# A change to a kernel

A Trainium2 kernel in Tile. Each change is traced through the code before it is run; then its result is given, and at the end why.

## The inputs

From the reference program:

~~~python
D_MODEL = 1024
BATCH = 1
SEQ = 512
DEPTH = 1
D_FF = 2816
NORM_EPS = 1e-6
SSD_HEAD_DIM = 64
SSD_HEADS = D_MODEL // SSD_HEAD_DIM
SSD_WIDTH = SSD_HEADS * SSD_HEAD_DIM
SSD_GROUPS = 2
SSD_STATE = 128
SSD_CONV = 4
SSD_CHUNK = 128
ATT_QK_DIM = 64
ATT_V_DIM = 2 * ATT_QK_DIM
ATT_HEADS = D_MODEL // ATT_V_DIM
ATT_WIDTH = ATT_HEADS * ATT_V_DIM
ATT_BLOCK = 128
MIX_WIDTH = SSD_WIDTH + ATT_WIDTH
CONV_CH = SSD_WIDTH + 2 * SSD_GROUPS * SSD_STATE
QK_WIDTH = ATT_HEADS * 2 * ATT_QK_DIM
IN_SIZES = (SSD_WIDTH, CONV_CH, SSD_HEADS, QK_WIDTH, QK_WIDTH, ATT_WIDTH)
IN_WIDTH = SSD_WIDTH + CONV_CH + SSD_HEADS + 2 * QK_WIDTH + ATT_WIDTH
kernel_name = "hymba_ssd_diffattn_macaron"
_drawn_inputs = setup_inputs
def setup_inputs(seed: int = 0) -> dict:
    key = jax.random.key(seed)
    ks = jax.random.split(key, 24)
    f32 = jnp.float32
    def nrm(k, shape, scale):
        return jax.random.normal(k, shape, f32) * scale
    def gain(k, shape):
        return 1.0 + 0.02 * jax.random.normal(k, shape, f32)
    dt0 = jnp.exp(jax.random.uniform(ks[9], (DEPTH, SSD_HEADS), f32, math.log(1e-3), math.log(1e-1)))
    dt_bias = dt0 + jnp.log(-jnp.expm1(-dt0))
    return {
        "x": jax.random.normal(ks[0], (BATCH, SEQ, D_MODEL), f32),
        "ffn1_norm_w": gain(ks[1], (DEPTH, D_MODEL)),
        "ffn1_w_gate": nrm(ks[2], (DEPTH, D_MODEL, D_FF), D_MODEL ** -0.5),
        "ffn1_w_up": nrm(ks[3], (DEPTH, D_MODEL, D_FF), D_MODEL ** -0.5),
        "ffn1_w_down": nrm(ks[4], (DEPTH, D_FF, D_MODEL), D_FF ** -0.5),
        "mix_norm_w": gain(ks[5], (DEPTH, D_MODEL)),
        "w_in": nrm(ks[6], (DEPTH, D_MODEL, IN_WIDTH), D_MODEL ** -0.5),
        "conv_w": nrm(ks[7], (DEPTH, SSD_CONV, CONV_CH), SSD_CONV ** -0.5),
        "conv_b": nrm(ks[8], (DEPTH, CONV_CH), 0.02),
        "dt_bias": dt_bias,
        "a_log": jnp.log(jax.random.uniform(ks[10], (DEPTH, SSD_HEADS), f32, 1.0, 16.0)),
        "d_skip": gain(ks[11], (DEPTH, SSD_HEADS)),
        "ssd_norm_w": gain(ks[12], (DEPTH, SSD_WIDTH)),
        "q_norm_w": gain(ks[13], (DEPTH, ATT_QK_DIM)),
        "k_norm_w": gain(ks[14], (DEPTH, ATT_QK_DIM)),
        "lambda_q1": nrm(ks[15], (DEPTH, ATT_QK_DIM), 0.1),
        "lambda_k1": nrm(ks[16], (DEPTH, ATT_QK_DIM), 0.1),
        "lambda_q2": nrm(ks[17], (DEPTH, ATT_QK_DIM), 0.1),
        "lambda_k2": nrm(ks[18], (DEPTH, ATT_QK_DIM), 0.1),
        "attn_subln_w": gain(ks[19], (DEPTH, ATT_V_DIM)),
        "w_out": nrm(ks[20], (DEPTH, MIX_WIDTH, D_MODEL), MIX_WIDTH ** -0.5),
        "ffn2_norm_w": gain(ks[21], (DEPTH, D_MODEL)),
        "ffn2_w_gate": nrm(ks[22], (DEPTH, D_MODEL, D_FF), D_MODEL ** -0.5),
        "ffn2_w_up": nrm(ks[23], (DEPTH, D_MODEL, D_FF), D_MODEL ** -0.5),
        "ffn2_w_down": nrm(jax.random.fold_in(key, 99), (DEPTH, D_FF, D_MODEL), D_FF ** -0.5),
    }
def setup_inputs(seed=0):
    import zlib
    import numpy as np
    out = dict(_drawn_inputs(seed))
    spreads = {}
    factors = {'ffn1_norm_w': 4.838,
     'conv_b': 3.971,
     'd_skip': 6.116,
     'ssd_norm_w': 5.592,
     'q_norm_w': 6.53,
     'k_norm_w': 6.83,
     'lambda_k1': 3.233,
     'lambda_k2': 5.079,
     'attn_subln_w': 6.822,
     'ffn2_norm_w': 8.0}
    for name, (base, spread) in spreads.items():
        noise = np.random.default_rng([zlib.crc32(name.encode()), seed]).standard_normal(out[name].shape)
        drawn = base * np.exp(spread * noise) if base else spread * noise
        out[name] = __import__('jax').numpy.asarray(drawn.astype(out[name].dtype))
    for name, factor in factors.items():
        out[name] = (out[name] * factor).astype(out[name].dtype)
    return out
~~~

## The kernel

This version passes the check below. Parts that the changes do not touch are left out, as marked.

~~~python
from contextlib import ExitStack
import concourse.bass as bass
import concourse.tile as tile
from concourse import mybir
from concourse.masks import make_identity
from concourse._compat import with_exitstack
F32 = mybir.dt.float32
F32R = mybir.dt.float32r
BF16 = mybir.dt.bfloat16
I32 = mybir.dt.int32
AF = mybir.ActivationFunctionType
ALU = mybir.AluOpType
AX = mybir.AxisListType.X
PSUM = bass.MemoryType.PSUM
DRAM = bass.MemoryType.DRAM
P = 128
T = 512
NB = T // P
KD = 8
NF = 22
EPS = 1e-6
PARTS1 = (6, 6, 6, 4)
PARTS2 = (4, 6, 6, 6)
LAMBDA_INIT = 0.2
EARLY1, EARLY2 = 0, 2
WARM = 11
C_N1, C_NM, C_N2, C_CW, C_CB, C_SUB = 0, 8, 16, 24, 72, 84
NCOL = 85
R_DTB, R_AL, R_DS, R_SN, R_QW, R_KW, R_LQ1, R_LK1, R_LQ2, R_LK2 = (
    0, 16, 32, 48, 1072, 1136, 1200, 1264, 1328, 1392)
NROW = 1456
@with_exitstack
def hymba_layer(ctx: ExitStack, tc: tile.TileContext, xT, gu1, dn1, wxbc, wdt, wz, wv, wqk,
                wo, gu2, dn2, cols, rows, out):
    nc = tc.nc
    V, S, G, PE = nc.vector, nc.scalar, nc.gpsimd, nc.tensor
    const = ctx.enter_context(tc.tile_pool(name="const", bufs=1))
    wpool = ctx.enter_context(tc.tile_pool(name="wpool", bufs=4))
    dram = ctx.enter_context(tc.tile_pool(name="dram", bufs=1, space=DRAM))
    pspool = ctx.enter_context(tc.tile_pool(name="psum", bufs=8, space=PSUM))
    def pM(name, dt=F32):
        return pspool.tile([P, T], dt, tag="P", name=name)
# ... lines 43 to 59 left out
    def ffn_pieces(gu, dn, parts, early):
        lst = []
        for kind, a, b in ffn_plan(parts, early):
            if kind == "std":
                lst.append(("plain", gu[a, b], 1024))
            elif kind == "seven":
                lst.append(("seven", gu[a, b], gu[a + 1, b]))
            else:
                f, n = sum(parts[:a]), parts[a]
                lst.append(("plain", dn[b, :, f * P:(f + n) * P], n * P))
        return lst
# ... lines 71 to 84 left out
    pool_hi = [False]
    def load_raw(src, n):
        raw = wpool.tile([P, 1024], F32, tag="raw", name="raw", bufs=3)
        nc.sync.dma_start(raw[:, :n], src)
        return raw
    def split_part(raw, hi, lo, a, b):
        if pool_hi[0]:
            G.tensor_scalar(hi[:, a:b], raw[:, a:b], 1.0, 1.0, op0=ALU.mult, op1=ALU.mult)
        else:
            S.copy(hi[:, a:b], raw[:, a:b])
        V.tensor_sub(lo[:, a:b], raw[:, a:b], hi[:, a:b].bitcast(F32))
    def hi_lo():
        return wpool.tile([P, 1024], F32R, tag="whi", name="whi"), wpool.tile([P, 1024], F32R, tag="wlo", name="wlo")
    def split_w(raw, n):
        hi, lo = hi_lo()
        split_part(raw, hi, lo, 0, n)
        return hi, lo
    def prep(upto):
        while len(ready) < min(upto, len(pieces)):
            i = len(ready)
            if pieces[i][0] == "plain":
                _, src, n = pieces[i]
                ready.append(split_w(load_raw(src, n), n))
                continue
            r1, r2 = load_raw(pieces[i][1], 1024), load_raw(pieces[i][2], 1024)
            b11, b21, b12, b22 = r1[:, :512], r1[:, 512:], r2[:, :512], r2[:, 512:]
            n = scratch["n"]
            t = scratch["t"][:, n % 2] if n > 1 else scratch["hp"].tile([P, 2048], F32, tag="hp", name="tw0")
            scratch["n"] += 1
            t1, t3, t2, t4 = (t[:, q * 512:(q + 1) * 512] for q in range(4))
            V.tensor_sub(t1, b12, b11)
            V.tensor_sub(t3, b22, b12)
            V.tensor_sub(t2, b22, t1)
            V.tensor_sub(t4, t2, b21)
            ready.append([split_w(r1, 1024), split_w(t[:, :1024], 1024), split_w(t[:, 1024:], 1024),
                          split_w(b22, 512)])
    def piece(ahead=2):
        i = taken[0]
        taken[0] += 1
        prep(i + 1 + ahead)
        return ready[i]
    def blk(w, k, width=P):
        return w[:, k * width:(k + 1) * width]
    def mm3(ps, w, k, xh, xl, start, stop):
        hi, lo = blk(w[0], k), blk(w[1], k)
        PE.matmul(ps, lhsT=hi, rhs=xh, start=start, stop=False)
        PE.matmul(ps, lhsT=hi, rhs=xl, start=False, stop=False)
        PE.matmul(ps, lhsT=lo, rhs=xh, start=False, stop=stop)
    xpool_cm = tc.tile_pool(name="x1", bufs=1, side="right")
    xpool = xpool_cm.__enter__()
    x1 = [xpool.tile([P, T], F32, name=f"x1_{d}") for d in range(KD)]
    zeros = const.tile([P, T], BF16, name="zeros")
# ... lines 137 to 139 left out
        PE.matmul(warm, lhsT=zeros[:, :P], rhs=zeros, start=i == 0, stop=i == WARM - 1)
    col = const.tile([P, NCOL], F32, name="col")
    ident = const.tile([P, P], F32, name="ident")
    make_identity(nc, ident)
    identr = const.tile([P, P], F32R, name="identr")
    S.copy(identr, ident)
    identb = const.tile([P, P], BF16, name="identb")
    V.tensor_copy(identb, ident)
    ones = const.tile([P, P], F32, name="ones")
    G.memset(ones, 1.0)
    triu = const.tile([P, P], F32, name="triu")
    G.memset(triu, 1.0)
    G.affine_select(triu, triu, pattern=[[1, P]], compare_op=ALU.is_ge, fill=0.0, base=0,
                    channel_multiplier=-1)
    cmask = const.tile([P, P], BF16, name="cmask")
    G.memset(cmask, 0.0)
    G.affine_select(cmask, cmask, pattern=[[-1, P]], compare_op=ALU.is_ge, fill=-1e30, base=0,
                    channel_multiplier=1)
    epst = const.tile([P, 1], F32, name="epst")
    G.memset(epst, EPS)
    tiny = ctx.enter_context(tc.tile_pool(name="tiny", bufs=2))
    xn_cm = tc.tile_pool(name="xn", bufs=1)
    xnpool = xn_cm.__enter__()
    def rsqrt(dst, v, shape, tag):
        y = tiny.tile(shape, F32, tag=f"rs_y{tag}", name="rs_y")
        t = tiny.tile(shape, F32, tag=f"rs_t{tag}", name="rs_t")
        ti = t.bitcast(I32)
        V.tensor_scalar(ti, v.bitcast(I32), 1, None, op0=ALU.arith_shift_right)
        V.tensor_scalar(y.bitcast(I32), ti, -1, 0x5F3759DF, op0=ALU.mult, op1=ALU.add)
        for it in range(3):
            V.tensor_mul(t, y, y)
            V.scalar_tensor_tensor(t, t, -0.5, v, op0=ALU.mult, op1=ALU.mult)
            V.scalar_tensor_tensor(dst if it == 2 else y, t, 1.5, y, op0=ALU.add, op1=ALU.mult)
    class Normed:
        def __init__(self, pool, sqp, wcol, name):
            self.sqp, self.pool = sqp, pool
            self.xh = pool.tile([P, KD, T], F32R, tag="xnh", name=f"xh{name}")
            self.xl = pool.tile([P, KD, T], F32R, tag="xnl", name=f"xl{name}")
            self.wcol, self.name = wcol, name
            self.acc = const.tile([P, T], F32, tag="nacc", name=f"acc{name}")
            self.rbc = const.tile([P, T], F32, tag="rbc", name=f"rbc{name}")
        def add(self, d, x):
            self.split(d, x)
            self.square(d, x)
        def split(self, d, x):
            w = col[:, self.wcol + d:self.wcol + d + 1]
            S.activation(self.xh[:, d, :], x, AF.Copy, scale=w)
            V.scalar_tensor_tensor(self.xl[:, d, :], x, w, self.xh[:, d, :].bitcast(F32),
                                   op0=ALU.mult, op1=ALU.subtract)
        def square(self, d, x):
            if d == 0:
                S.activation(self.acc, x, AF.Square)
            else:
                first = self.name == "1"
                sq = pP("sq") if first else self.sqp.tile([P, T], F32, tag="sq", name="sq", bufs=1)
                S.activation(sq, x, AF.Square)
                (V if first else G).tensor_add(self.acc, sq, self.acc)
        def finish(self):
# ... lines 198 to 200 left out
            self.v = tiny.tile([P, NB], F32, tag="nv", name=f"v{self.name}")
            V.tensor_scalar(self.v, ps[:, :NB], 1.0 / 1024, EPS, op0=ALU.mult, op1=ALU.add)
            self.r = tiny.tile([P, NB], F32, tag="nr", name=f"r{self.name}")
# ... lines 204 to 216 left out
    pool_hi[0] = True
    for i in range(2):
        first.append(wpool.tile([P, 1024], F32, tag="raw", name="raw", bufs=3))
# ... lines 220 to 229 left out
    pool_hi[0] = False
    prep(4)
    def ffn(xn, x, done, name, parts, early):
        sp_cm = tc.tile_pool(name=f"str{name}", bufs=1)
        hp_cm = tc.tile_pool(name=f"ffn{name}", bufs=5)
        sp, hp = sp_cm.__enter__(), hp_cm.__enter__()
        ah = sp.tile([P, 4, 7, 256], F32R, name=f"ah{name}")
        al = sp.tile([P, 4, 7, 256], F32R, name=f"al{name}")
        def operands(i):
            tx = hp.tile([P, 8, 256], F32, tag="hp", name="tx")
            for k, at in ((i, 6), (i + 4, 0)):
                c = xn.wcol + k
                V.scalar_tensor_tensor(tx[:, at:at + 2, :].rearrange("p a b -> p (a b)"), x[k], col[:, c:c + 1],
                                       xn.rbc, op0=ALU.mult, op1=ALU.mult)
            V.tensor_add(tx[:, 2], tx[:, 7], tx[:, 1])
            V.tensor_sub(tx[:, 3], tx[:, 2], tx[:, 6])
            V.tensor_sub(tx[:, 4], tx[:, 6], tx[:, 7])
            V.tensor_sub(tx[:, 5], tx[:, 0], tx[:, 3])
            S.copy(ah[:, i], tx[:, 0:7])
            V.tensor_sub(al[:, i], tx[:, 0:7], ah[:, i].bitcast(F32))
        def h_pair(g, u):
            h = hp.tile([P, 2, 2, T], F32R, tag="hp", name="h")
            S.activation(g, g, AF.Silu)
            V.tensor_mul(u, u, g)
            S.copy(h[:, 0], u)
            V.tensor_sub(h[:, 1], u, h[:, 0].bitcast(F32))
            return h
        def product(ps, a, w, off):
            for i in range(4):
                hi, lo = (z[:, off + i * P:off + (i + 1) * P] for z in w)
                PE.matmul(ps, lhsT=hi, rhs=ah[:, i, a], start=i == 0, stop=False)
                PE.matmul(ps, lhsT=hi, rhs=al[:, i, a], start=False, stop=False)
                PE.matmul(ps, lhsT=lo, rhs=ah[:, i, a], start=False, stop=i == 3)
# ... lines 263 to 284 left out
        def down(pi, d):
            n = parts[pi]
            w = piece()
            ps = pP(f"dn{name}_{pi}_{d}")
            for k in range(n):
                h = hs[pi][k // 2]
                mm3(ps, w, k, h[:, 0, k % 2], h[:, 1, k % 2], k == 0, k == n - 1)
            V.scalar_tensor_tensor(x[d], ps, 0.5, x[d], op0=ALU.mult, op1=ALU.add)
            if pi == len(parts) - 1:
                done(d)
        def std(f, g):
# ... lines 296 to 312 left out
            if f % 2 and g:
                gu0 = hp.tile([P, 2, 2, T], F32, tag="hp", name="gu0")
# ... lines 315 to 318 left out
        scratch["t"] = xn.pool.tile([P, 2, 2048], F32, tag="xnh", name=f"tw{name}")
        scratch["n"], scratch["hp"] = 0, hp
        tmp = xn.pool.tile([P, 4, 1024], F32, tag="xnl", name=f"cw{name}")
# ... lines 322 to 337 left out
    xsave = dram.tile([KD, P, T], F32, name="xsave")
    nm = [None]
    def done1(d):
        if d == 0:
            nm[0] = Normed(xnpool, xpool, C_NM, "m")
        nm[0].add(d, x1[d])
        G.dma_start(xsave[d], x1[d])
    ffn(n1, x1, done1, "1", PARTS1, EARLY1)
    nm = nm[0]
    xpool_cm.__exit__(None, None, None)
    mix_cm = tc.tile_pool(name="mix", bufs=1)
    mix = mix_cm.__enter__()
    row = mix.tile([P, NROW], F32, name="row")
    nc.sync.dma_start(row, rows.partition_broadcast(P))
    vhl = [[mix.tile([P, NB, 256], F32R, tag=f"v{z}{g}", name=f"v{z}{g}") for z in "hl"] for g in range(4)]
    lam = const.tile([P, 1], F32, name="lam")
    wqk_row = const.tile([P, P], F32, name="wqk_row")
    arow = const.tile([P, 16], F32, name="arow")
    def small_consts():
        pr = tiny.tile([P, 2, 64], F32, tag="lamp", name="lamp")
        V.tensor_mul(pr[:, 0, :], row[:, R_LQ1:R_LQ1 + 64], row[:, R_LK1:R_LK1 + 64])
        V.tensor_mul(pr[:, 1, :], row[:, R_LQ2:R_LQ2 + 64], row[:, R_LK2:R_LK2 + 64])
        sm = tiny.tile([P, 2], F32, tag="lams", name="lams")
        V.tensor_reduce(sm, pr, axis=AX, op=ALU.add)
        S.activation(sm, sm, AF.Exp)
        V.tensor_sub(lam, sm[:, 0:1], sm[:, 1:2])
        V.tensor_scalar(lam, lam, LAMBDA_INIT, None, op0=ALU.add)
        for t in range(2):
            V.scalar_tensor_tensor(wqk_row[:, t * 64:(t + 1) * 64], row[:, R_QW:R_QW + 64], 0.125,
                                   row[:, R_KW:R_KW + 64], op0=ALU.mult, op1=ALU.mult)
        S.activation(arow, row[:, R_AL:R_AL + 16], AF.Exp)
        V.tensor_scalar(arow, arow, -1.0, None, op0=ALU.mult)
    ssd_cm = tc.tile_pool(name="ssd", bufs=1)
    ssd = ssd_cm.__enter__()
    xs = ssd.tile([P, NB, 1024], F32, name="xs")
    sz = ssd.tile([P, NB, 1024], F32, name="sz")
    bT = ssd.tile([P, 2, T], F32, name="bT")
    cT = ssd.tile([P, 2, T], F32, name="cT")
    btok = ssd.tile([P, NB, 2, P], F32, name="btok")
    dts = ssd.tile([P, NB, 16], F32, name="dts")
    acs = ssd.tile([P, NB, 16], F32, name="acs")
    ea = ssd.tile([P, NB, 16], F32, name="ea")
    dsd = ssd.tile([P, NB, 16], F32, name="dsd")
    cdec = ssd.tile([P, NB, 16], F32, name="cdec")
    acs_d = dram.tile([64, P], F32, name="acs_d")
    ysave = dram.tile([P, KD, NB, P], F32, name="ysave")
    cv_cm = tc.tile_pool(name="conv", bufs=2)
    cv = cv_cm.__enter__()
    def conv_tile(t, ps):
        u = cv.tile([P, T + 3], F32, tag="u", name="u")
        G.memset(u[:, 0:3], 0.0)
        V.tensor_mul(u[:, 3:], ps, nm.rbc)
        a = cv.tile([P, T], F32, tag="a", name="a")
        def cw(i):
            c = C_CW + t * 4 + i
            return col[:, c:c + 1]
# ... lines 394 to 398 left out
        else:
            dst = cv.tile([P, T], F32, tag="xst", name="xst")
        S.activation(dst, a, AF.Silu)
        return dst
    def conv_tr(t, dst):
        if t < 10:
            pt = pM(f"xt{t}")
            for j in range(NB):
                PE.transpose(blk(pt, j), dst[:, j * P:(j + 1) * P], ident)
            o = xs[:, :, t * P:(t + 1) * P] if t < 8 else btok[:, :, t - 8, :]
            S.copy(o, pt.rearrange("p (a b) -> p a b", a=NB))
    def dt_proj():
        w = piece()
        ws = cv.tile([P, KD, 48], F32R, tag="dtw", name="dtw", bufs=1)
# ... lines 413 to 415 left out
        ps = pM("psdt")
# ... lines 417 to 422 left out
        raw = cv.tile([48, T], F32, tag="dtr", name="dtr", bufs=1)
        S.copy(raw, ps[:48, :])
        pt = pM("psdtT")
# ... lines 426 to 428 left out
    def dt_finish(pt):
        sh = [P, NB, 16]
        def tt(name):
            return tiny.tile(sh, F32, tag=name, name=name, bufs=1)
        x = tt("dtx")
        pv = pt[:, :192].rearrange("p (a b) -> p a b", a=NB)
        S.copy(x, pv[:, :, 32:48])
        V.tensor_tensor(x, pv[:, :, 0:16], x, op=ALU.add)
        V.tensor_tensor(x, x, nm.r.unsqueeze(2).to_broadcast(sh), op=ALU.mult)
# ... lines 438 to 440 left out
        S.activation(u, u, AF.Exp, scale=-1.0)
        s = tt("dt_s")
        V.tensor_scalar(s, u, 2.0, None, op0=ALU.add)
# ... lines 444 to 451 left out
        V.scalar_tensor_tensor(p, p, 2.0, s, op0=ALU.add, op1=ALU.mult)
        V.scalar_tensor_tensor(dts, x, 0.0, p, op0=ALU.max, op1=ALU.add)
# ... lines 454 to 466 left out
        at = cv.tile([64, P], F32, tag="acsT", name="acsT", bufs=1)
# ... lines 468 to 475 left out
        ps = [pP(f"xbc{n}{i}") for i in range(2)]
# ... lines 477 to 494 left out
        for t, dst in pend:
# ... lines 496 to 500 left out
    hr = const.tile([P, NB], F32, name="hr")
    V.tensor_scalar(hr, nm.r, 0.5, None, op0=ALU.mult)
    e2 = const.tile([P, NB], F32, name="e2")
    V.tensor_scalar(e2, nm.v, EPS, None, op0=ALU.mult)
    def tok_proj(name, cb, ahead=2):
        ws = [piece(ahead), piece(ahead)]
        for half in range(2):
            ps = pJ(f"{name}_{half}")
            psv = ps.rearrange("p (b c) -> p b c", c=256)
            for jj in range(2):
                j = half * 2 + jj
                o = psv[:, jj, :]
                for k in range(KD):
                    w = ws[k // 4]
                    hi, lo = blk(w[0], k % 4, 256), blk(w[1], k % 4, 256)
                    xh, xl = nm.xh[:, k, j * P:(j + 1) * P], nm.xl[:, k, j * P:(j + 1) * P]
                    PE.matmul(o, lhsT=xh, rhs=hi, start=k == 0, stop=False)
                    PE.matmul(o, lhsT=xh, rhs=lo, start=False, stop=False)
                    PE.matmul(o, lhsT=xl, rhs=hi, start=False, stop=k == KD - 1)
                if jj == 1:
                    cb(half, psv)
                yield
    state = ssd.tile([P, 2, T], F32, name="state")
    sview = lambda a: a.rearrange("p (a b) -> p a b", b=64)
    def z_group(g):
        def cb(half, ps):
            for jj in range(2):
                j = half * 2 + jj
                zr = sz[:, j, g * 256:(g + 1) * 256]
                th = sb.tile([P, 256], F32, tag="th", name="th")
                S.activation(th, ps[:, jj, :], AF.Tanh, scale=hr[:, j:j + 1])
                S.activation(zr, ps[:, jj, :], AF.Copy, scale=hr[:, j:j + 1])
                V.scalar_tensor_tensor(zr, th, 1.0, zr, op0=ALU.add, op1=ALU.mult)
        return tok_proj(f"z{g}", cb)
    def v_group(g):
        def cb(half, ps):
            for jj in range(2):
                j = half * 2 + jj
                h, lo = (z[:, j, :] for z in vhl[g])
                S.activation(h, ps[:, jj, :], AF.Copy, scale=nm.r[:, j:j + 1])
                V.scalar_tensor_tensor(lo, ps[:, jj, :], nm.r[:, j:j + 1],
                                       h.bitcast(F32), op0=ALU.mult, op1=ALU.subtract)
        return tok_proj(f"v{g}", cb)
    ssq = [ssd.tile([P, NB], F32, name=f"ssq{g}") for g in range(2)]
    def ssd_a(c, g):
        hs = slice(g * 8, g * 8 + 8)
        sh = [P, 8, 64]
        cs = slice(c * P, (c + 1) * P)
        ab = sb.tile([P, 8, P], F32, tag="ab", name="ab", bufs=3)
        nc.sync.dma_start(ab, acs_d[c * 16 + g * 8:c * 16 + g * 8 + 8, :].partition_broadcast(P))
        pcb = pM(f"cb{c}{g}")
        PE.matmul(pcb[:, :P], lhsT=bT[:, g, cs], rhs=cT[:, g, cs], start=True, stop=True)
        cbm = sb.tile([P, P], F32, tag="cbm", name="cbm")
        V.tensor_mul(cbm, pcb[:, :P], triu)
        for h in range(8):
            S.activation(ab[:, h, :], ab[:, h, :], AF.Relu, bias=acs[:, c, g * 8 + h:g * 8 + h + 1], scale=-1.0)
        S.activation(ab, ab, AF.Exp, scale=-1.0)
        xg = sview(xs[:, c, g * 512:(g + 1) * 512])
        xdt = sb.tile(sh, F32, tag="xdt", name="xdt")
        V.tensor_tensor(xdt, xg, dts[:, c, hs].unsqueeze(2).to_broadcast(sh), op=ALU.mult)
        V.tensor_tensor(ab, ab, cbm.unsqueeze(1).to_broadcast([P, 8, P]), op=ALU.mult)
        xdd = None
        if c < NB - 1:
            xdd = sb.tile(sh, F32, tag="xdd", name="xdd", bufs=1)
            V.tensor_tensor(xdd, xdt, dsd[:, c, hs].unsqueeze(2).to_broadcast(sh), op=ALU.mult)
        y = sb.tile(sh, F32, tag="y", name="y")
        for h in range(8):
            S.activation(y[:, h, :], xg[:, h, :], AF.Copy, scale=row[:, R_DS + g * 8 + h:R_DS + g * 8 + h + 1])
        return ab, xdt, xdd, y
    pds = {}
    def ssd_o(c, g, m, xdt, xdd, y):
# ... lines 572 to 575 left out
        if c > 0:
            PE.matmul(pd[1], lhsT=cT[:, g, cs], rhs=state[:, g, :], start=True, stop=True)
            yo = sb.tile(sh, F32, tag="yo", name="yo", bufs=1)
# ... lines 579 to 589 left out
    def ssd_d(c, g, m, xdt, xdd, y):
        pd = pds.pop((c, g))
        for h in range(8):
            PE.matmul(pd[0][:, h * 64:(h + 1) * 64], lhsT=m[:, h, :], rhs=xdt[:, h, :], start=True, stop=True)
        V.tensor_tensor(y, sview(pd[0]), y, op=ALU.add)
        zt = sview(sz[:, c, g * 512:(g + 1) * 512])
        V.tensor_mul(zt, zt, y)
        S.activation(y, zt, AF.Square, accum_out=ssq[g][:, c:c + 1])
    def ssd_n(g):
        ss = tiny.tile([P, NB], F32, tag="ss", name=f"ss{g}")
        V.tensor_scalar(ss, ssq[g], 1.0 / 512, EPS, op0=ALU.mult, op1=ALU.add)
        rr = tiny.tile([P, NB], F32, tag="ssr", name="ssr")
        rsqrt(rr, ss, [P, NB], "s")
        sl = slice(g * 512, (g + 1) * 512)
        for c in range(NB):
            V.scalar_tensor_tensor(sz[:, c, sl], sz[:, c, sl], rr[:, c:c + 1], row[:, R_SN + g * 512:R_SN + (g + 1) * 512],
                                   op0=ALU.mult, op1=ALU.mult)
    def ssd_c(c, g):
        yt = sb.tile([P, 4, P], F32, tag="yt", name="yt")
        pt = pM(f"yt{c}{g}")
        for i in range(4):
            PE.transpose(blk(pt, i), sz[:, c, g * 512 + i * P:g * 512 + (i + 1) * P], ident)
        S.copy(yt.rearrange("p a b -> p (a b)"), pt)
        nc.sync.dma_start(ysave[:, g * 4:g * 4 + 4, c, :], yt)
    steps = [(c, g) for g in range(2) for c in range(NB)]
    units = [z_group(0), z_group(1), v_group(0), z_group(2), z_group(3), v_group(1), v_group(2), v_group(3)]
    def unit(n=1):
        while n and units:
            try:
                next(units[0])
                n -= 1
            except StopIteration:
                units.pop(0)
    unit()
    for t, dst in last_conv:
        conv_tr(t, dst)
    cv_cm.__exit__(None, None, None)
    sb_cm = tc.tile_pool(name="ssdb", bufs=2)
# ... lines 628 to 631 left out
    for n, s in enumerate(steps):
# ... lines 633 to 640 left out
        if n in (5, 6):
            for c in (0, 1) if n == 5 else (2, 3):
                ssd_c(c, 0)
        unit()
    unit(32)
    def last_ssd():
        for c in range(NB):
            ssd_c(c, 1)
    def rsqrt_act(dst, v, shape):
        y = tiny.tile(shape, F32, tag="ra_y", name="ra_y")
        t = tiny.tile(shape, F32, tag="ra_t", name="ra_t")
        S.activation(y, v, AF.Ln)
        S.activation(y, y, AF.Exp, scale=-0.5)
        V.tensor_mul(t, y, y)
        V.scalar_tensor_tensor(t, t, -0.5, v, op0=ALU.mult, op1=ALU.mult)
        V.scalar_tensor_tensor(dst, t, 1.5, y, op0=ALU.add, op1=ALU.mult)
    sub = const.tile([P, 1], F32, name="sub")
    V.tensor_scalar(sub, col[:, C_SUB:C_SUB + 1], 1.0 - LAMBDA_INIT, None, op0=ALU.mult)
    def qk_half(h, half, ps):
        sq = at.tile([P, 2, 256], F32, tag="sq", name="sqk")
        S.activation(sq, ps, AF.Square)
        ss = tiny.tile([P, 2, 4], F32, tag="qss", name="qss")
        V.tensor_reduce(ss, sq.rearrange("p a (b c) -> p a b c", c=64), axis=AX, op=ALU.add)
        V.scalar_tensor_tensor(ss, ss, 1.0 / 64, e2[:, 2 * half:2 * half + 2].unsqueeze(2).to_broadcast([P, 2, 4]),
                               op0=ALU.mult, op1=ALU.add)
        rs = tiny.tile([P, 2, 4], F32, tag="qrs", name="qrs", bufs=6)
        rsqrt_act(rs, ss, [P, 2, 4])
        qf = at.tile([P, 2, P], F32, tag="qf", name="qf")
        V.tensor_tensor(qf, ps[:, :, 0:P], wqk_row.unsqueeze(1).to_broadcast([P, 2, P]), op=ALU.mult)
        kf = at.tile([P, 2, 2, 64], F32, tag="kf", name="kf")
        V.tensor_tensor(kf, ps[:, :, P:].rearrange("p a (b c) -> p a b c", c=64),
                        rs[:, :, 2:4].unsqueeze(3).to_broadcast([P, 2, 2, 64]), op=ALU.mult)
        qf = qf.rearrange("p a (b c) -> p (a b) c", c=64)
        kf = kf.rearrange("p a b c -> p (a b) c")
        qs = at.tile([P, 4, 2, 64], F32R, tag="qs", name="qs", bufs=3)
        kh = at.tile([P, 4, 2, 64], F32R, tag="kh", name="kh", bufs=3)
        kl = at.tile([P, 4, 2, 64], F32R, tag="kl", name="kl", bufs=3)
        S.copy(qs[:, :, 0, :], qf)
        G.tensor_sub(qs[:, :, 1, :], qf, qs[:, :, 0, :].bitcast(F32))
        kd = kf.unsqueeze(2).to_broadcast([P, 4, 2, 64])
        S.copy(kh, kd)
        G.tensor_tensor(kl, kd, kh.bitcast(F32), op=ALU.subtract)
        qk[h].append((rs, qs, kh, kl))
    qk = {}
    def qk_proj(h):
        qk[h] = []
        return tok_proj(f"qk{h}", lambda half, ps: qk_half(h, half, ps), 0 if h else 2)
    qkT = {}
    def qk_tr(h):
        res = []
        for t in range(2):
            for si, tag in enumerate(("qT", "khT", "klT")):
                pt = pM(f"{tag}{h}{t}", F32R)
                for j in range(NB):
                    s = qk[h][j // 2][1 + si]
                    PE.transpose(blk(pt, j), s[:, (j % 2) * 2 + t].rearrange("p a b -> p (a b)"), identr)
                d = at.tile([P, T], F32R, tag=f"{tag}{t}", name=tag)
                if si == 2:
                    V.tensor_copy(d, pt.bitcast(F32))
                else:
                    S.copy(d, pt.bitcast(F32))
                res.append(d)
        qkT[h] = res
    sm = {}
    def att_s(h, i):
        K = (i + 1) * P
        kc = max(K, 256)
        if i < 2:
            ps2 = pM(f"sc{h}{i}").rearrange("p (a b) -> p a b", a=2)
            ps = [ps2[:, t] for t in range(2)]
        else:
            ps = [pM(f"sc{h}{i}{t}") for t in range(2)]
        for t in range(2):
            qT, khT, klT = qkT[h][3 * t:3 * t + 3]
            PE.matmul(ps[t][:, :kc], lhsT=blk(qT, i), rhs=khT[:, :kc], start=True, stop=False)
            PE.matmul(ps[t][:, :kc], lhsT=blk(qT, i), rhs=klT[:, :kc], start=False, stop=False)
            PE.matmul(ps[t][:, i * P:K], lhsT=identb, rhs=cmask, start=False, stop=True)
        rs = qk[h][i // 2][0][:, i % 2, :]
        nmx = tiny.tile([P, 2], F32, tag="nmx", name="nmx")
        if i < 2:
            V.tensor_reduce(nmx, ps2[:, :, :K], axis=AX, op=ALU.max, negate=True)
        else:
            for t in range(2):
                V.tensor_reduce(nmx[:, t:t + 1], ps[t][:, :K], axis=AX, op=ALU.max, negate=True)
        V.tensor_mul(nmx, nmx, rs[:, 0:2])
        pe = at.tile([P, 2, T], F32, tag="pe", name="pe", bufs=3)
        l = tiny.tile([P, 2], F32, tag="l", name="l")
        for t in range(2):
            S.activation(pe[:, t, :K], ps[t][:, :K], AF.Exp, bias=nmx[:, t:t + 1], scale=rs[:, t:t + 1],
                         accum_out=l[:, t:t + 1])
        V.reciprocal(l, l)
        V.scalar_tensor_tensor(l[:, 1:2], l[:, 1:2], -1.0, lam, op0=ALU.mult, op1=ALU.mult)
        G.tensor_scalar(pe[:, 0, :K], pe[:, 0, :K], l[:, 0:1], 1.0, op0=ALU.mult, op1=ALU.mult)
        V.scalar_tensor_tensor(pe[:, 0, :K], pe[:, 1, :K], l[:, 1:2], pe[:, 0, :K], op0=ALU.mult, op1=ALU.add)
        sm[h, i] = pe
    def att_t(h, i):
        K = (i + 1) * P
        pe = sm[h, i]
        pt = pM(f"at{h}{i}")
        for kb in range(i + 1):
            PE.transpose(blk(pt, kb), pe[:, 0, kb * P:(kb + 1) * P], ident)
        pv = pt[:, :K].rearrange("p (a b) -> p a b", b=P)
        dh = atH[:, 0:i + 1, i * P:(i + 1) * P]
        S.copy(dh, pv)
        V.tensor_tensor(atL[:, 0:i + 1, i * P:(i + 1) * P], pv, dh.bitcast(F32), op=ALU.subtract)
    osqs = {}
    def att_av(h):
        po = pM(f"o{h}")
        vh, vl = (z[:, :, h % 2 * P:(h % 2 + 1) * P] for z in vhl[h // 2])
        for kb in range(NB):
            n0 = min(kb * P, 256)
            st = dict(lhsT=vh[:, kb, :])
            PE.matmul(po[:, n0:], rhs=atH[:, kb, n0:], start=kb == 0, stop=False, **st)
            PE.matmul(po[:, n0:], rhs=atL[:, kb, n0:], start=False, stop=False, **st)
            PE.matmul(po[:, n0:], lhsT=vl[:, kb, :], rhs=atH[:, kb, n0:], start=False,
                      stop=kb == NB - 1)
        osq = at.tile([P, T], F32, tag="osq", name="osq")
        S.activation(osq, po, AF.Square)
        S.activation(oT[:, h, :], po, AF.Copy, scale=sub[:, 0:1])
        osqs[h] = osq
    def att_n(h):
        osq = osqs[h]
        pm = pM(f"om{h}")
        PE.matmul(pm, lhsT=ones, rhs=osq, start=True, stop=True)
        y0 = osq
        v = at.tile([P, T], F32, tag="ov", name="ov")
        S.activation(v, pm, AF.Identity, scale=1.0 / 128, bias=epst)
        S.activation(y0, v, AF.Ln)
        S.activation(y0, y0, AF.Exp, scale=-0.5)
        o = oT[:, h, :]
        G.tensor_mul(o, o, y0)
        S.activation(y0, y0, AF.Square)
        G.tensor_mul(v, v, y0)
        G.tensor_scalar(v, v, -0.5, 1.5, op0=ALU.mult, op1=ALU.add)
        G.tensor_mul(o, o, v)
    yhl = []
    def y_split():
        yh = xnpool.tile([P, KD, T], F32R, tag="xnh", name="yh")
        yl = xnpool.tile([P, KD, T], F32R, tag="xnl", name="yl")
        for t in range(0, KD, 2):
            yt = wpool.tile([P, 1024], F32, tag="raw", name="yt", bufs=3)
            nc.sync.dma_start(yt, ysave[:, t:t + 2].rearrange("p a b c -> p (a b c)"))
            h = yh[:, t:t + 2, :].rearrange("p a b -> p (a b)")
            G.tensor_scalar(h, yt, 1.0, 1.0, op0=ALU.mult, op1=ALU.mult)
            V.tensor_sub(yl[:, t:t + 2, :].rearrange("p a b -> p (a b)"), yt, h.bitcast(F32))
        yhl.extend((yh, yl))
    wo_ps = {}
    ohl = {}
    def o_split(h):
        g = h // 2
        if g not in ohl:
            ohl[g] = [mix.tile([P, 2, T], F32R, tag=f"v{z}{g}", name=f"o{z}{g}") for z in "hl"]
        oh, ol = (z[:, h % 2, :] for z in ohl[g])
        S.copy(oh, oT[:, h, :])
        V.tensor_sub(ol, oT[:, h, :], oh.bitcast(F32))
    def y_part(d):
        w = piece()
        for k in range(KD):
            mm3(wo_ps[d], w, k, yhl[0][:, k, :], yhl[1][:, k, :], k == 0, False)
            if k == 3:
                yield
        yield
    def o_part(d, k0, k1):
        w = piece()
        for k in range(k0, k1):
            oh, ol = (z[:, k % 2, :] for z in ohl[k // 2])
            mm3(wo_ps[d], w, k - k0, oh, ol, False, k == KD - 1)
        yield
    def wo_fill(d):
        return [y_part(d), y_part(d + 1), o_part(d, 0, 4), o_part(d + 1, 0, 4)]
    fillers = []
    def fill():
        while fillers:
            try:
                next(fillers[0])
                return
            except StopIteration:
                fillers.pop(0)
    f0 = qk_proj(0)
    next(f0)
    last_ssd()
    sb_cm.__exit__(None, None, None)
    ssd_cm.__exit__(None, None, None)
    at_cm = tc.tile_pool(name="att", bufs=1)
    at = at_cm.__enter__()
    tc.keep_in_program_order(S.preload_act_table_set("natural_log_exp_and_others"))
    oT = at.tile([P, KD, T], F32, tag="oT", name="oT")
    atH = at.tile([P, NB, T], F32R, name="atH")
    atL = at.tile([P, NB, T], F32R, name="atL")
    G.memset(atH[:, 3, 256:384].bitcast(F32), 0.0)
    G.memset(atL[:, 3, 256:384].bitcast(F32), 0.0)
    for _ in f0:
        pass
    fillers += [qk_proj(h) for h in range(1, 8)]
    fill()
    fill()
    pool_hi[0] = True
    for h in range(8):
        qk_tr(h)
        fill()
        if h > 0:
            att_t(h - 1, 2)
            att_t(h - 1, 3)
        att_s(h, 0)
        att_s(h, 1)
        if h > 0:
            att_av(h - 1)
            if h % 2 == 0:
                o_split(h - 2)
        prep(taken[0] + 1)
        fill()
        if h == 6:
            pool_hi[0] = False
# ... lines 854 to 856 left out
        att_t(h, 0)
        att_s(h, 2)
        if h > 0:
            att_n(h - 1)
            if h % 2 == 0:
                o_split(h - 1)
        prep(taken[0] + 2)
        fill()
        att_t(h, 1)
        att_s(h, 3)
        if h == 7:
            wo_ps[2], wo_ps[3] = pM("wo2"), pM("wo3")
            fillers += wo_fill(2)
        fill()
    fill()
    att_t(7, 2)
    fill()
    att_t(7, 3)
    fill()
    att_av(7)
    o_split(6)
    fill()
    wo_ps[4], wo_ps[5] = pJ("wo4"), pJ("wo5")
    fillers += wo_fill(4)
    att_n(7)
    while fillers:
        fill()
    o_split(7)
    at_cm.__exit__(None, None, None)
    x2pool = ctx.enter_context(tc.tile_pool(name="x2", bufs=1, side="right"))
    x2 = [x2pool.tile([P, T], F32, name=f"x2_{d}") for d in range(KD)]
# ... lines 888 to 890 left out
    def wo_done(d):
        V.tensor_tensor(x2[d], wo_ps[d], x2[d], op=ALU.add)
        n2.add(d, x2[d])
    for d in range(6):
# ... lines 895 to 905 left out
    def done2(d):
        nc.sync.dma_start(out[d], x2[d])
    ffn(n2, x2, done2, "2", PARTS2, EARLY2)
def kernel(**inputs):
# ... lines 910 to 913 left out
    def c(v):
        return np.ascontiguousarray(v)
    arrays = {}
    arrays["xT"] = c(a["x"][0].T.reshape(KD, P, T))
    def stat(w):
        k, n = w.shape[0] // P, w.shape[1] // P
        return c(w.reshape(k, P, n, P).transpose(2, 1, 0, 3))
    def ffn(i):
        g, u, d = (a[f"ffn{i}_w_{s}"][0] for s in ("gate", "up", "down"))
        gu = c(np.stack([stat(g), stat(u)], 1).reshape(NF, 2, P, 1024))
        return gu, stat(d).reshape(KD, P, NF * P)
# ... lines 925 to 929 left out
    def mov(m):
        g = m.shape[1] // 256
        return c(m.reshape(2, 4, P, g, 256).transpose(3, 0, 2, 1, 4).reshape(g, 2, P, 1024))
# ... lines 933 to 937 left out
    def cl(v):
        return v.reshape(-1, P).T
# ... lines 940 to 947 left out
    args = [nc.dram_tensor(f"in_{n}", v.shape, mybir.dt.from_np(v.dtype), kind="ExternalInput").ap()
            for n, v in arrays.items()]
    args.append(nc.dram_tensor("out_x", (KD, P, T), F32, kind="ExternalOutput").ap())
# ... lines 951 to 956 left out
~~~

## The check

Each version is built for the chip and then run in the instruction-level simulator with its race detector on. The run must end, and the outputs must be finite and agree with the reference within bounds. A version can fail by a data race, a semaphore race, a deadlock, NaN or inf, wrong values, a read of memory that it has not written, or a refusal by the build. The simulator fills memory that was never written with NaN and refuses most reads of bytes that still belong to an earlier tile. Tile gives a tile its slot at its first write; tiles of one tag take their slots in the order in which the code first writes them, while other ready work may be reordered; a deadlock over slots is found when the kernel is built. The race detector takes semaphore waits and drains, with what follows from them, as order. Queue order serves between TensorE's matmuls and transposes, except in the row-tile case below; on another engine it does not order a compute instruction's write after an earlier compute instruction's read, whatever the distance. It also counts as data races, when nothing orders them, two engines on one PSUM bank and 32-partition quadrant, reads included; two matmuls from different row tiles of one tiling mode into one bank and quadrant; and two Pool instructions in which different Q7 cores both read or both write the same 16 partitions, the cores being counted from each operand's start partition. A wait on an engine's compute instruction covers its earlier compute instructions. Most reads of SBUF or PSUM bytes last written under another tensor's name are refused, padding included.

## Change 1, to the kernel above

~~~diff
--- before.py
+++ after.py
@@ -349,8 +349,9 @@
     mix = mix_cm.__enter__()
     row = mix.tile([P, NROW], F32, name="row")
     nc.sync.dma_start(row, rows.partition_broadcast(P))
-    vhl = [[mix.tile([P, NB, 256], F32R, tag=f"v{z}{g}", name=f"v{z}{g}") for z in "hl"] for g in range(4)]
+    vt = [mix.tile([P, NB, 256], F32, tag=f"v{g}", name=f"v{g}") for g in range(4)]
     lam = const.tile([P, 1], F32, name="lam")
+    nlam = const.tile([P, 1], F32, name="nlam")
     wqk_row = const.tile([P, P], F32, name="wqk_row")
     arow = const.tile([P, 16], F32, name="arow")
     def small_consts():
@@ -361,7 +362,7 @@
         V.tensor_reduce(sm, pr, axis=AX, op=ALU.add)
         S.activation(sm, sm, AF.Exp)
         V.tensor_sub(lam, sm[:, 0:1], sm[:, 1:2])
-        V.tensor_scalar(lam, lam, LAMBDA_INIT, None, op0=ALU.add)
+        V.tensor_scalar(nlam, lam, -1.0, -LAMBDA_INIT, op0=ALU.mult, op1=ALU.add)
         for t in range(2):
             V.scalar_tensor_tensor(wqk_row[:, t * 64:(t + 1) * 64], row[:, R_QW:R_QW + 64], 0.125,
                                    row[:, R_KW:R_KW + 64], op0=ALU.mult, op1=ALU.mult)
@@ -536,10 +537,7 @@
         def cb(half, ps):
             for jj in range(2):
                 j = half * 2 + jj
-                h, lo = (z[:, j, :] for z in vhl[g])
-                S.activation(h, ps[:, jj, :], AF.Copy, scale=nm.r[:, j:j + 1])
-                V.scalar_tensor_tensor(lo, ps[:, jj, :], nm.r[:, j:j + 1],
-                                       h.bitcast(F32), op0=ALU.mult, op1=ALU.subtract)
+                S.activation(vt[g][:, j, :], ps[:, jj, :], AF.Copy, scale=nm.r[:, j:j + 1])
         return tok_proj(f"v{g}", cb)
     ssq = [ssd.tile([P, NB], F32, name=f"ssq{g}") for g in range(2)]
     def ssd_a(c, g):
@@ -646,9 +644,9 @@
     def last_ssd():
         for c in range(NB):
             ssd_c(c, 1)
-    def rsqrt_act(dst, v, shape):
-        y = tiny.tile(shape, F32, tag="ra_y", name="ra_y")
-        t = tiny.tile(shape, F32, tag="ra_t", name="ra_t")
+    def rsqrt_act(dst, v, shape, tag=""):
+        y = tiny.tile(shape, F32, tag=f"ra_y{tag}", name="ra_y")
+        t = tiny.tile(shape, F32, tag=f"ra_t{tag}", name="ra_t")
         S.activation(y, v, AF.Ln)
         S.activation(y, y, AF.Exp, scale=-0.5)
         V.tensor_mul(t, y, y)
@@ -665,22 +663,12 @@
                                op0=ALU.mult, op1=ALU.add)
         rs = tiny.tile([P, 2, 4], F32, tag="qrs", name="qrs", bufs=6)
         rsqrt_act(rs, ss, [P, 2, 4])
-        qf = at.tile([P, 2, P], F32, tag="qf", name="qf")
+        qf = at.tile([P, 2, P], F32, tag="qf", name="qf", bufs=4)
         V.tensor_tensor(qf, ps[:, :, 0:P], wqk_row.unsqueeze(1).to_broadcast([P, 2, P]), op=ALU.mult)
-        kf = at.tile([P, 2, 2, 64], F32, tag="kf", name="kf")
-        V.tensor_tensor(kf, ps[:, :, P:].rearrange("p a (b c) -> p a b c", c=64),
+        kf = at.tile([P, 2, P], F32, tag="kf", name="kf", bufs=4)
+        V.tensor_tensor(kf.rearrange("p a (b c) -> p a b c", c=64), ps[:, :, P:].rearrange("p a (b c) -> p a b c", c=64),
                         rs[:, :, 2:4].unsqueeze(3).to_broadcast([P, 2, 2, 64]), op=ALU.mult)
-        qf = qf.rearrange("p a (b c) -> p (a b) c", c=64)
-        kf = kf.rearrange("p a b c -> p (a b) c")
-        qs = at.tile([P, 4, 2, 64], F32R, tag="qs", name="qs", bufs=3)
-        kh = at.tile([P, 4, 2, 64], F32R, tag="kh", name="kh", bufs=3)
-        kl = at.tile([P, 4, 2, 64], F32R, tag="kl", name="kl", bufs=3)
-        S.copy(qs[:, :, 0, :], qf)
-        G.tensor_sub(qs[:, :, 1, :], qf, qs[:, :, 0, :].bitcast(F32))
-        kd = kf.unsqueeze(2).to_broadcast([P, 4, 2, 64])
-        S.copy(kh, kd)
-        G.tensor_tensor(kl, kd, kh.bitcast(F32), op=ALU.subtract)
-        qk[h].append((rs, qs, kh, kl))
+        qk[h].append((rs, qf, kf))
     qk = {}
     def qk_proj(h):
         qk[h] = []
@@ -688,32 +676,28 @@
     qkT = {}
     def qk_tr(h):
         res = []
-        for t in range(2):
-            for si, tag in enumerate(("qT", "khT", "klT")):
-                pt = pM(f"{tag}{h}{t}", F32R)
-                for j in range(NB):
-                    s = qk[h][j // 2][1 + si]
-                    PE.transpose(blk(pt, j), s[:, (j % 2) * 2 + t].rearrange("p a b -> p (a b)"), identr)
-                d = at.tile([P, T], F32R, tag=f"{tag}{t}", name=tag)
-                if si == 2:
-                    V.tensor_copy(d, pt.bitcast(F32))
-                else:
-                    S.copy(d, pt.bitcast(F32))
-                res.append(d)
+        for si, tag in enumerate(("qT", "kT")):
+            pt = pM(f"{tag}{h}")
+            for j in range(NB):
+                PE.transpose(blk(pt, j), qk[h][j // 2][1 + si][:, j % 2, :], ident)
+            d = at.tile([P, T], F32, tag=tag, name=tag, bufs=2)
+            S.copy(d, pt)
+            res.append(d)
         qkT[h] = res
-    sm = {}
+    ls, sm, aT = {}, {}, {}
     def att_s(h, i):
         K = (i + 1) * P
-        kc = max(K, 256)
+        if i == 0:
+            ls[h] = tiny.tile([P, 2, NB], F32, tag="l", name="l", bufs=3)
         if i < 2:
             ps2 = pM(f"sc{h}{i}").rearrange("p (a b) -> p a b", a=2)
             ps = [ps2[:, t] for t in range(2)]
         else:
             ps = [pM(f"sc{h}{i}{t}") for t in range(2)]
+        qT, kT = qkT[h]
         for t in range(2):
-            qT, khT, klT = qkT[h][3 * t:3 * t + 3]
-            PE.matmul(ps[t][:, :kc], lhsT=blk(qT, i), rhs=khT[:, :kc], start=True, stop=False)
-            PE.matmul(ps[t][:, :kc], lhsT=blk(qT, i), rhs=klT[:, :kc], start=False, stop=False)
+            r = slice(t * 64, t * 64 + 64)
+            PE.matmul(ps[t][:, :K], lhsT=qT[r, i * P:K], rhs=kT[r, :K], start=True, stop=False)
             PE.matmul(ps[t][:, i * P:K], lhsT=identb, rhs=cmask, start=False, stop=True)
         rs = qk[h][i // 2][0][:, i % 2, :]
         nmx = tiny.tile([P, 2], F32, tag="nmx", name="nmx")
@@ -723,56 +707,56 @@
             for t in range(2):
                 V.tensor_reduce(nmx[:, t:t + 1], ps[t][:, :K], axis=AX, op=ALU.max, negate=True)
         V.tensor_mul(nmx, nmx, rs[:, 0:2])
-        pe = at.tile([P, 2, T], F32, tag="pe", name="pe", bufs=3)
-        l = tiny.tile([P, 2], F32, tag="l", name="l")
+        pe = at.tile([P, 2, K], F32, tag=f"pe{i}", name="pe", bufs=2)
+        l = ls[h][:, :, i]
         for t in range(2):
-            S.activation(pe[:, t, :K], ps[t][:, :K], AF.Exp, bias=nmx[:, t:t + 1], scale=rs[:, t:t + 1],
+            S.activation(pe[:, t], ps[t][:, :K], AF.Exp, bias=nmx[:, t:t + 1], scale=rs[:, t:t + 1],
                          accum_out=l[:, t:t + 1])
-        V.reciprocal(l, l)
-        V.scalar_tensor_tensor(l[:, 1:2], l[:, 1:2], -1.0, lam, op0=ALU.mult, op1=ALU.mult)
-        G.tensor_scalar(pe[:, 0, :K], pe[:, 0, :K], l[:, 0:1], 1.0, op0=ALU.mult, op1=ALU.mult)
-        V.scalar_tensor_tensor(pe[:, 0, :K], pe[:, 1, :K], l[:, 1:2], pe[:, 0, :K], op0=ALU.mult, op1=ALU.add)
+        c = tiny.tile([P, 1], F32, tag="lc", name="lc")
+        V.reciprocal(c, l[:, 1:2])
+        V.scalar_tensor_tensor(c, l[:, 0:1], nlam[:, 0:1], c, op0=ALU.mult, op1=ALU.mult)
+        V.scalar_tensor_tensor(pe[:, 0], pe[:, 1], c[:, 0:1], pe[:, 0], op0=ALU.mult, op1=ALU.add)
         sm[h, i] = pe
     def att_t(h, i):
         K = (i + 1) * P
-        pe = sm[h, i]
+        pe = sm.pop((h, i))
         pt = pM(f"at{h}{i}")
         for kb in range(i + 1):
             PE.transpose(blk(pt, kb), pe[:, 0, kb * P:(kb + 1) * P], ident)
-        pv = pt[:, :K].rearrange("p (a b) -> p a b", b=P)
-        dh = atH[:, 0:i + 1, i * P:(i + 1) * P]
-        S.copy(dh, pv)
-        V.tensor_tensor(atL[:, 0:i + 1, i * P:(i + 1) * P], pv, dh.bitcast(F32), op=ALU.subtract)
-    osqs = {}
+        aT[h, i] = at.tile([P, K], F32, tag=f"aT{i}", name="aT", bufs=2)
+        S.copy(aT[h, i], pt[:, :K])
+    ons = {}
     def att_av(h):
         po = pM(f"o{h}")
-        vh, vl = (z[:, :, h % 2 * P:(h % 2 + 1) * P] for z in vhl[h // 2])
-        for kb in range(NB):
-            n0 = min(kb * P, 256)
-            st = dict(lhsT=vh[:, kb, :])
-            PE.matmul(po[:, n0:], rhs=atH[:, kb, n0:], start=kb == 0, stop=False, **st)
-            PE.matmul(po[:, n0:], rhs=atL[:, kb, n0:], start=False, stop=False, **st)
-            PE.matmul(po[:, n0:], lhsT=vl[:, kb, :], rhs=atH[:, kb, n0:], start=False,
-                      stop=kb == NB - 1)
-        osq = at.tile([P, T], F32, tag="osq", name="osq")
-        S.activation(osq, po, AF.Square)
-        S.activation(oT[:, h, :], po, AF.Copy, scale=sub[:, 0:1])
-        osqs[h] = osq
-    def att_n(h):
-        osq = osqs[h]
-        pm = pM(f"om{h}")
-        PE.matmul(pm, lhsT=ones, rhs=osq, start=True, stop=True)
-        y0 = osq
-        v = at.tile([P, T], F32, tag="ov", name="ov")
-        S.activation(v, pm, AF.Identity, scale=1.0 / 128, bias=epst)
-        S.activation(y0, v, AF.Ln)
-        S.activation(y0, y0, AF.Exp, scale=-0.5)
-        o = oT[:, h, :]
-        G.tensor_mul(o, o, y0)
-        S.activation(y0, y0, AF.Square)
-        G.tensor_mul(v, v, y0)
-        G.tensor_scalar(v, v, -0.5, 1.5, op0=ALU.mult, op1=ALU.add)
-        G.tensor_mul(o, o, v)
+        for i in range(NB):
+            a = aT.pop((h, i))
+            for kb in range(i + 1):
+                PE.matmul(blk(po, i), lhsT=blk(a, kb), rhs=vt[h // 2][:, kb, h % 2 * P:(h % 2 + 1) * P],
+                          start=kb == 0, stop=kb == i)
+        oss = tiny.tile([P, NB], F32, tag="oss", name="oss")
+        junk = at.tile([P, P], F32, tag="junk", name="junk")
+        for i in range(NB):
+            S.activation(junk, blk(po, i), AF.Square, accum_out=oss[:, i:i + 1])
+        ov = tiny.tile([P, NB], F32, tag="ov", name="ov")
+        l0 = ls[h][:, 0, :]
+        V.scalar_tensor_tensor(ov, l0, EPS, l0, op0=ALU.mult, op1=ALU.mult)
+        V.scalar_tensor_tensor(ov, oss, 1.0 / 128, ov, op0=ALU.mult, op1=ALU.add)
+        orr = tiny.tile([P, NB], F32, tag="orr", name="orr")
+        rsqrt_act(orr, ov, [P, NB], "o")
+        on = ons[h] = at.tile([P, NB, P], F32, tag="on", name="on", bufs=2)
+        V.tensor_tensor(on, po.rearrange("p (a b) -> p a b", a=NB), orr.unsqueeze(2).to_broadcast([P, NB, P]), op=ALU.mult)
+    ohl = {}
+    def att_o(h):
+        g = h // 2
+        if g not in ohl:
+            ohl[g] = [mix.tile([P, 2, T], F32R, tag=f"{z}{g}", name=f"o{z}{g}") for z in ("v", "ol")]
+        pt = pM(f"oT{h}")
+        on = ons.pop(h)
+        for i in range(NB):
+            PE.transpose(blk(pt, i), on[:, i, :], ident)
+        oh, ol = (z[:, h % 2, :] for z in ohl[g])
+        S.activation(oh, pt, AF.Copy, scale=sub[:, 0:1])
+        V.scalar_tensor_tensor(ol, pt, sub[:, 0:1], oh.bitcast(F32), op0=ALU.mult, op1=ALU.subtract)
     yhl = []
     def y_split():
         yh = xnpool.tile([P, KD, T], F32R, tag="xnh", name="yh")
@@ -781,18 +765,10 @@
             yt = wpool.tile([P, 1024], F32, tag="raw", name="yt", bufs=3)
             nc.sync.dma_start(yt, ysave[:, t:t + 2].rearrange("p a b c -> p (a b c)"))
             h = yh[:, t:t + 2, :].rearrange("p a b -> p (a b)")
-            G.tensor_scalar(h, yt, 1.0, 1.0, op0=ALU.mult, op1=ALU.mult)
+            S.copy(h, yt)
             V.tensor_sub(yl[:, t:t + 2, :].rearrange("p a b -> p (a b)"), yt, h.bitcast(F32))
         yhl.extend((yh, yl))
     wo_ps = {}
-    ohl = {}
-    def o_split(h):
-        g = h // 2
-        if g not in ohl:
-            ohl[g] = [mix.tile([P, 2, T], F32R, tag=f"v{z}{g}", name=f"o{z}{g}") for z in "hl"]
-        oh, ol = (z[:, h % 2, :] for z in ohl[g])
-        S.copy(oh, oT[:, h, :])
-        V.tensor_sub(ol, oT[:, h, :], oh.bitcast(F32))
     def y_part(d):
         w = piece()
         for k in range(KD):
@@ -824,17 +800,11 @@
     at_cm = tc.tile_pool(name="att", bufs=1)
     at = at_cm.__enter__()
     tc.keep_in_program_order(S.preload_act_table_set("natural_log_exp_and_others"))
-    oT = at.tile([P, KD, T], F32, tag="oT", name="oT")
-    atH = at.tile([P, NB, T], F32R, name="atH")
-    atL = at.tile([P, NB, T], F32R, name="atL")
-    G.memset(atH[:, 3, 256:384].bitcast(F32), 0.0)
-    G.memset(atL[:, 3, 256:384].bitcast(F32), 0.0)
     for _ in f0:
         pass
     fillers += [qk_proj(h) for h in range(1, 8)]
     fill()
     fill()
-    pool_hi[0] = True
     for h in range(8):
         qk_tr(h)
         fill()
@@ -843,26 +813,21 @@
             att_t(h - 1, 3)
         att_s(h, 0)
         att_s(h, 1)
-        if h > 0:
-            att_av(h - 1)
-            if h % 2 == 0:
-                o_split(h - 2)
         prep(taken[0] + 1)
         fill()
         if h == 6:
-            pool_hi[0] = False
             y_split()
             wo_ps[0], wo_ps[1] = pJ("wo0"), pJ("wo1")
             fillers += wo_fill(0)
-        att_t(h, 0)
+        if h > 0:
+            att_av(h - 1)
         att_s(h, 2)
-        if h > 0:
-            att_n(h - 1)
-            if h % 2 == 0:
-                o_split(h - 1)
         prep(taken[0] + 2)
         fill()
+        att_t(h, 0)
         att_t(h, 1)
+        if h > 1:
+            att_o(h - 2)
         att_s(h, 3)
         if h == 7:
             wo_ps[2], wo_ps[3] = pM("wo2"), pM("wo3")
@@ -874,14 +839,16 @@
     att_t(7, 3)
     fill()
     att_av(7)
-    o_split(6)
+    att_o(6)
     fill()
     wo_ps[4], wo_ps[5] = pJ("wo4"), pJ("wo5")
     fillers += wo_fill(4)
-    att_n(7)
+    fill()
+    fill()
+    fill()
+    att_o(7)
     while fillers:
         fill()
-    o_split(7)
     at_cm.__exit__(None, None, None)
     x2pool = ctx.enter_context(tc.tile_pool(name="x2", bufs=1, side="right"))
     x2 = [x2pool.tile([P, T], F32, name=f"x2_{d}") for d in range(KD)]
~~~

### Trace

1. The hunks, in order.
- `vhl` (eight F32R tiles) becomes `vt`, four F32 tiles [P,4,256], tags v0..v3 in `mix` (bufs=1); `nlam` is new.
- `nlam = -lam - LAMBDA_INIT` replaces the in-place add.
- `v_group` writes `vt[g]` with one ScalarE copy.
- `rsqrt_act` gains a tag suffix.
- `qk_half` keeps `qf`, `kf` as F32 [P,2,128], bufs=4; the hi/lo split goes.
- `qk_tr` makes one `qT` and one `kT` [P,512] F32, bufs=2.
- `att_s`: one score matmul on 64 partitions `r`, then the mask matmul; `ls[h]`, `pe{i}`, `lc` are new.
- `att_t` writes `aT{i}`; `att_av` gives token-major `po` and normalises into `on`; `att_o` transposes and splits into `ohl` (tags v{g}, ol{g}); `att_n` and `o_split` go.
- `y_split` copies on ScalarE; `pool_hi` stays False.
- `oT`, `atH`, `atL` and two memsets go; the loop order and the tail change.

2. Layout of the transposes. `ps[:, :, 0:P]` holds q as two 64-column maps, and `wqk_row` is filled for both. After `PE.transpose(blk(pt, j), qk[h][j // 2][1 + si][:, j % 2, :], ident)`, `qT` has map 0 on partitions 0-63 and map 1 on 64-127, token block j in columns j*128. `kT` matches. All four blocks are written before `S.copy(d, pt)`. Both operands are F32 in SBUF and the output is one bank.

3. The score matmuls, h=0, i=0, K=128. `ps2 = pM(...)` is one [P,512] fp32 tile, 2 KiB per partition, one bank. `ps[0]` is columns 0-255 and `ps[1]` columns 256-511 of that bank. TensorE receives in order:
- M1: `lhsT=qT[0:64, 0:128]`, `rhs=kT[0:64, :128]`, output columns 0-127, partitions 0-127.
- M2: `lhsT=identb`, `rhs=cmask`, 128 rows, columns 0-127.
- M3: `lhsT=qT[64:128, 0:128]`, `rhs=kT[64:128, :128]`, columns 256-383, partitions 0-127.
- M4: the mask on columns 256-383.

The Trainium skill, "TensorE: Matmul & The Clock Gate", says the row position of a tile follows the start partition of `lhsT` and `rhs`. M1 is therefore row tile 0 and M3 row tile 64, both with 64 rows and 128 columns, one tiling mode. In the old code the `qT` blocks spanned 128 partitions, so no row tiles existed.

4. Is anything ordering M1 before M3? Both write the same bank on all four quadrants. The check counts two matmuls from different row tiles of one tiling mode into one bank and quadrant as a race, and it withholds queue order across row tiles. The Trainium skill, "PSUM — Partial Sum Buffer", states that different row tiles cannot use one bank at the same time, that software has to synchronise them, and that such a pair was measured to raise a collision error or give wrong sums. Tile gives two TensorE instructions queue order only. M3's waits concern `qT` and `kT`, written by ScalarE in `qk_tr` before M1; those carry no knowledge of M1's completion. The slot wait of `ps2` also precedes M1. M2 lies between them, but it is a plain matmul, neither a semaphore wait nor a drain, and the printed code adds none. The mode changes 64, 128, 64 across M1-M3; whether the builder inserts a drain there is not printed and is not assumed. `prep` and `fill` are called outside `att_s`, so no other code lands inside the t loop. The pair is unordered.

5. Other trips. i=1, K=256: M1 writes columns 0-255, M3 columns 256-511, the same single bank, the same pair. i=2 and i=3 use `pM(f"sc{h}{i}{t}")`, one tile and one bank per t, so the row tiles are kept apart there. The pair thus recurs 16 times, first in `att_s(0, 0)`, and last in `att_s(7, 1)`.

6. Written-bits in `ps2`. M3's `start=True` clears the bank's bits, but group 0 has ended with M2 and is only read afterwards; M4 adds on columns M3 set. The reduce reads `ps2[:, :, :K]`, exactly the written columns. In `att_av` group i finishes at `stop=kb == i` before group i+1 starts, and `po` is read after all four.

7. Values. Old: p0/l0 − lam·p1/l1. New: `c = l0·nlam/l1`, `pe0 = p0 + c·p1`, which is l0 times the old row. The norm uses `ov = oss/128 + EPS·l0²`, so l0 cancels exactly. `l0 = ls[h][:, 0, :]` is indexed by token partition and block i, as `po` and `oss` are. l0 lies in [1, 512], finite. `sub` is per value channel and is applied after the transpose in `att_o`, where channels lie on partitions. `nlam` is written in `small_consts`, whose call is among the lines left out; it replaces a write at the same place. The algebra agrees.

8. Slots in `at` and `tiny`. `pe2`, `pe3` of head h are read by `att_t(h, 2/3)` in trip h+1, before `att_s(h+1, 2)`; two slots suffice. `aT0` of head h is read in `att_av(h)` in trip h+1, before `att_t(h+1, 0)`. `on(h-1)` is written in trip h while `on(h-2)` is still unread and `on(h-3)` was read in trip h-1: two live, bufs=2. In the tail `att_av(7)` writes `on(7)` with `on(6)` live and `on(5)` read in trip 7. `ls` has three slots for two live heads. `qrs` keeps six slots and its readers `att_s(h, 3)` stay in trip h.

9. Tag v{g} reuse with bufs=1. `ohl[g]` is first written in `att_o(2g)` in trip 2g+2; the last reader of `vt[g]` is `att_av(2g+1)`, earlier in the same trip. For g=3, `att_o(6)` follows `att_av(7)`. Both tiles are 4096 bytes per partition. No cycle forms.

10. Fillers. Five `fill()` calls per trip become four here as before (count: after `qk_tr`, after `prep`, after `prep`, at the end: four). Each `qk_proj` yields four times and two are taken before the loop, so `qk_proj(7)` ends at the second fill of trip 6. Then: trip 6 fills 3-4 run `y_part(0)`; trip 7 fills 1-2 run `y_part(1)`; fill 3 runs `o_part(0, 0, 4)`, reading heads 0-3, written by `att_o(3)` in trip 5. The later `o_part(4/5, 0, 4)` read the same heads. The calls for k 4-7 are left out, after `att_o(7)`.

11. Space and removed blocks. `mix` goes from 8×4096 to 4×4096 plus 4×4096 bytes. `att` loses `oT`, `atH`, `atL` (32 KiB), `qs`/`kh`/`kl` (18 KiB) and gains smaller tiles. The removed memsets covered `atH`/`atL` only. `po` now stays live through `rsqrt_act` within one call; the definitions of `pJ` and `pP` are left out, so the bank total is not formed.

12. Weighing. Slots, first writes and algebra close on printed lines. The open item is steps 3-5: row tiles 0 and 64 write one bank in `att_s(0, 0)` with no wait or drain printed between them, on every schedule. A precision difference from plain fp32 matmuls would show only at the end of the run, later than this. The forecast is a data race reported at M3 of the first head's first score block.

Verdict before the run: it fails with a data race (chance of passing: 17 in 100).

### Result

The version failed with a data race.

~~~text
PsumBankConflict: PSUM bank conflict (core 0): PE WRITE(sc00_5870) and the earlier PE WRITE(sc00_5870) both use PSUM bank 0, partitions 0-31, and nothing orders them: the earlier instruction is PE instruction #3604 and engine PE is only synchronized with PE instructions through #3584. PSUM collision: two Tensor Engine matmuls from different row tiles (stationary operands at SBUF partitions 0 and 64, tiling mode 64x128) write the same PSUM bank quadrant (partitions 0-127 and 0-127) without ordering. The PE array runs different row tiles of one tiling mode concurrently; on trn2 this is NRT error 1004 (PSUM_COLLISION) at 4 or more fp32 columns per matmul and silently wrong sums at 1-2 columns.
Prior Instruction I-5871 :  PE Matmult wait:S[Activation_49]>=461 out=[dt.float32@sc00_5870_set:[[512, 128], [1, 128]]] in=[dt.float32@kT_5842_set:[[512, 64], [1, 128]], dt.float32@qT_5835_set:[[512, 64], [1, 128]]] start_tensor_calc=True stop_tensor_calc=False tile_size=(64, 128) tile_position=(0, 0) 
Current Instruction I-5873 :  PE Matmult out=[dt.float32@sc00_5870_set+256:[[512, 128], [1, 128]]] in=[dt.float32@kT_5842_set+32768:[[512, 64], [1, 128]], dt.float32@qT_5835_set+32768:[[512, 64], [1, 128]]] start_tensor_calc=True stop_tensor_calc=False tile_size=(64, 128) tile_position=(64, 0) 
~~~

## Trying a fix

Steps 3 to 5 found it: `sc00` is `ps2`, I-5871 is M1 (row tile 0), I-5873 is M3 (row tile 64, offset +256), both in bank 0, with PE synchronised only through #3584. Each `t` needs its own bank, as i=2, 3 have; this also mends i=1.

~~~diff
--- before.py
+++ after.py
@@ -690,9 +690,5 @@
         if i == 0:
             ls[h] = tiny.tile([P, 2, NB], F32, tag="l", name="l", bufs=3)
-        if i < 2:
-            ps2 = pM(f"sc{h}{i}").rearrange("p (a b) -> p a b", a=2)
-            ps = [ps2[:, t] for t in range(2)]
-        else:
-            ps = [pM(f"sc{h}{i}{t}") for t in range(2)]
+        ps = [pM(f"sc{h}{i}{t}") for t in range(2)]
         qT, kT = qkT[h]
         for t in range(2):
@@ -702,9 +698,6 @@
         rs = qk[h][i // 2][0][:, i % 2, :]
         nmx = tiny.tile([P, 2], F32, tag="nmx", name="nmx")
-        if i < 2:
-            V.tensor_reduce(nmx, ps2[:, :, :K], axis=AX, op=ALU.max, negate=True)
-        else:
-            for t in range(2):
-                V.tensor_reduce(nmx[:, t:t + 1], ps[t][:, :K], axis=AX, op=ALU.max, negate=True)
+        for t in range(2):
+            V.tensor_reduce(nmx[:, t:t + 1], ps[t][:, :K], axis=AX, op=ALU.max, negate=True)
         V.tensor_mul(nmx, nmx, rs[:, 0:2])
         pe = at.tile([P, 2, K], F32, tag=f"pe{i}", name="pe", bufs=2)
~~~

Two live tiles never share a bank, and a reused slot waits for its readers, which waited for its matmuls; so row tiles 0 and 64 stay apart. Each early block takes one bank more: in trip 7, `wo0` and `wo1` leave six, and two blocks need four, released by their own reductions and exponentials. No hold cycle appears. Values are unchanged. The remaining risk is a later fault or a bound that the first race hid. Chance of passing: 88 in 100.

The patched version passed the check.

The run confirms that two tiles per block clear the conflict, and that no slot deadlock or wrong value follows in the simulator; the patched version was not run on a chip. It cures the fault, adding no wait by hand. It gives up the single bank and the single reduction for i=0 and i=1. The forecast's count of six banks left beside `wo0` and `wo1` rests on the left-out definition of `pJ`.

## Why change 1 failed

The rule stands in the message and in the Trainium skill, "PSUM — Partial Sum Buffer": two matmuls from different row tiles of one tiling mode must not write one PSUM bank and 32-partition quadrant with nothing ordering them, even at disjoint columns. The original kernel also shared `ps2`, but there `lhsT=blk(qT, i)` spanned 128 partitions, so no row tiles existed and queue order sufficed.

On trn2 overlapping writes from two row tiles of one tiling mode were measured to raise an error or give wrong sums; here M2, a matmul in another mode, stands between M1 and M3, and this kernel on a chip is not run.

The trace in hindsight. Steps 3 and 4 decided it. The message settles step 4's doubt: the builder inserted no drain between the pair. Step 4 is inexact where it speaks of M3's waits: M3 is printed with none, and the ScalarE wait stands on M1.

Step 10 is false in "Five `fill()` calls per trip become four": the loop has four calls per trip both before and after the change.

Steps 7, 10 and 11 rested partly on left-out lines (the `small_consts` call, the later `o_part` calls, `pJ`, `pP`). The patched version keeps those lines and the fp32 matmuls and passes, so in the simulator those doubts and step 12's precision doubt close. The trace named no second fault, and the run showed none.

To carry over. When a change slices a matmul's `lhsT` and `rhs` to start at different partitions, such as 0 and 64, check whether their outputs share a PSUM bank and 32-partition quadrant with no wait or drain between them. Disjoint columns and TensorE queue order do not protect two row tiles of one tiling mode.
